# A change to a kernel

A Trainium2 kernel in Tile. Each change is traced through the code before it is run; then its result is given, and at the end why.

## The inputs

From the reference program:

~~~python
D_MODEL = 1024
BATCH = 1
SEQ = 256
DEPTH = 2
HEAD_DIM = 64
Q_BLOCK = 128
MIX_W = 256
N_BRANCH = 4
SB_HEADS = 4
NSA_HEADS = 4
NSA_GATES = 3
CMP_LEN = 32
CMP_STRIDE = 16
SEL_LEN = 64
SEL_TOPK = 16
WINDOW = 512
RET_HEADS = 4
RET_CHUNK = 128
GLA_HEADS = 4
GLA_DK = 32
GLA_DV = 64
GLA_LOWRANK = 16
GLA_TAU = 16.0
GLA_CHUNK = 64
PEER_HEADS = 8
N_KEYS = 128
N_EXPERTS = N_KEYS * N_KEYS
PEER_TOPK = 16
PEER_QDIM = 256
PEER_BLOCK = 128
DN_ALPHA = (2 * DEPTH) ** 0.25
DN_BETA = (8 * DEPTH) ** -0.25
LN_EPS = 1e-5
NEG = -1e30
IN_WIDTHS = (
    MIX_W, MIX_W, MIX_W,
    NSA_HEADS * HEAD_DIM,
    HEAD_DIM, HEAD_DIM, HEAD_DIM, HEAD_DIM, HEAD_DIM, HEAD_DIM,
    NSA_HEADS * NSA_GATES,
    MIX_W, MIX_W, MIX_W, MIX_W,
    GLA_HEADS * GLA_DK, GLA_HEADS * GLA_DK,
    GLA_HEADS * GLA_DV, GLA_HEADS * GLA_DV,
    GLA_LOWRANK,
    N_BRANCH * D_MODEL,
)
IN_TOTAL = sum(IN_WIDTHS)
kernel_name = 'hybrid_sb_nsa_ret_gla_peer_deepnorm'
def setup_inputs(seed: int = 0) -> dict:
    key = jax.random.key(seed)
    ks = jax.random.split(key, 24)
    f32 = jnp.float32
    L = DEPTH
    def nrm(k, shape, scale):
        return jax.random.normal(k, shape, f32) * scale
    return {
        'x': nrm(ks[0], (BATCH, SEQ, D_MODEL), 1.0),
        'ln_in_g': 1.0 + nrm(ks[1], (D_MODEL,), 0.02),
        'ln_in_b': nrm(ks[2], (D_MODEL,), 0.02),
        'w_in': nrm(ks[3], (L, D_MODEL, IN_TOTAL), D_MODEL ** -0.5),
        'nsa_cmp_pos': nrm(ks[4], (L, CMP_LEN, HEAD_DIM), 0.1),
        'nsa_cmp_wk': nrm(ks[5], (L, CMP_LEN * HEAD_DIM, HEAD_DIM), (CMP_LEN * HEAD_DIM) ** -0.5),
        'nsa_cmp_wv': nrm(ks[6], (L, CMP_LEN * HEAD_DIM, HEAD_DIM), (CMP_LEN * HEAD_DIM) ** -0.5),
        'ret_gn_g': 1.0 + nrm(ks[7], (L, MIX_W), 0.02),
        'ret_gn_b': nrm(ks[8], (L, MIX_W), 0.02),
        'gla_w_alpha': nrm(ks[9], (L, GLA_LOWRANK, GLA_HEADS * GLA_DK), GLA_LOWRANK ** -0.5),
        'gla_b_alpha': nrm(ks[10], (L, GLA_HEADS * GLA_DK), 0.1),
        'gla_norm_g': 1.0 + nrm(ks[11], (L, GLA_HEADS * GLA_DV), 0.02),
        'w_branch': nrm(ks[12], (L, N_BRANCH, MIX_W, D_MODEL), DN_BETA * MIX_W ** -0.5),
        'w_out': nrm(ks[13], (L, D_MODEL, D_MODEL), DN_BETA * D_MODEL ** -0.5),
        'ln1_g': 1.0 + nrm(ks[14], (L, D_MODEL), 0.02),
        'ln1_b': nrm(ks[15], (L, D_MODEL), 0.02),
        'peer_wq': nrm(ks[16], (L, D_MODEL, PEER_HEADS * PEER_QDIM), D_MODEL ** -0.5),
        'peer_keys': nrm(ks[17], (L, PEER_HEADS, 2, N_KEYS, PEER_QDIM // 2), (PEER_QDIM // 2) ** -0.5),
        'peer_u': nrm(ks[18], (L, N_EXPERTS, D_MODEL), D_MODEL ** -0.5),
        'peer_v': nrm(ks[19], (L, N_EXPERTS, D_MODEL), DN_BETA * PEER_HEADS ** -0.5),
        'ln2_g': 1.0 + nrm(ks[20], (L, D_MODEL), 0.02),
        'ln2_b': nrm(ks[21], (L, D_MODEL), 0.02),
    }
def setup_inputs(seed=0):
    import zlib
    import numpy as np
    out = dict(_drawn_inputs(seed))
    spreads = {}
    factors = {'nsa_cmp_pos': 5.289,
     'ret_gn_g': 25.381,
     'ret_gn_b': 25.373,
     'gla_w_alpha': 4.853,
     'gla_b_alpha': 8.0,
     'gla_norm_g': 24.595,
     'nsa_cmp_wk': 3.246}
    for name, (base, spread) in spreads.items():
        noise = np.random.default_rng([zlib.crc32(name.encode()), seed]).standard_normal(out[name].shape)
        drawn = base * np.exp(spread * noise) if base else spread * noise
        out[name] = jnp.asarray(drawn.astype(out[name].dtype))
    for name, factor in factors.items():
        out[name] = (out[name] * factor).astype(out[name].dtype)
    return out
~~~

## The kernel

This version passes the check below. Parts that the changes do not touch are left out, as marked.

~~~python
import math
from contextlib import ExitStack, nullcontext
import numpy as np
import concourse.bass as bass
import concourse.tile as tile
from concourse import mybir
from concourse._compat import with_exitstack
F32 = mybir.dt.float32
F32R = mybir.dt.float32r
F16 = mybir.dt.float16
I32 = mybir.dt.int32
U32 = mybir.dt.uint32
AF = mybir.ActivationFunctionType
ALU = mybir.AluOpType
AX = mybir.AxisListType
PSUM = bass.MemoryType.PSUM
P = 128
S = 256
D = 1024
ND = D // P
DEPTH = 2
ALPHA = (2 * DEPTH) ** 0.25
EPS = 1e-5
NEG = -1e30
NB = 128
RUNS = [16, 8, 5, 4, 3, 2, 2, 2] + [1] * 8
NCAND = sum(RUNS)
N_T = 18
PIECES = (((0, 512), (512, 1024)), ((0, 512), (512, 768), (768, 1024)))
GSCALE = 2.0 ** 15
TG = 64
TD = S - TG
NP = P // 2
AHEAD = 6
_parts = [
    ("glat", 9 * 128), ("ones", 128),
    ("sbmask", 128), ("sbbias", 128), ("negtri", 128), ("negones", 128),
    ("nd", 256), ("cmpb", 2 * 4 * 15), ("anyc", 2), ("sel", 128),
    ("ret", 4 * 256),
]
GROUPS = {"a": ("glat", "ones"), "b": ("sbmask", "sbbias", "negtri", "negones"),
          "c": ("nd", "cmpb", "anyc", "sel"), "d": ("ret",)}
COFF = {}
_o = 0
for _n, _w in _parts:
    COFF[_n] = (_o, _w)
    _o += _w
CWID = _o
def make_consts():
    c = np.zeros((P, CWID), np.float64)
    def put(name, a):
        o, w = COFF[name]
        c[: a.shape[0], o:o + w] = a.reshape(a.shape[0], w)
    i = np.arange(P)
    s_, t_ = i[:, None], i[None, :]
    strict = (s_ < t_).astype(np.float64)
    put("sbmask", strict)
    put("sbbias", np.where(strict > 0, 0.0, NEG))
    put("negtri", -(s_ >= t_).astype(np.float64))
    put("negones", -np.ones((P, P)))
    ret = np.zeros((P, 4, 256))
    for h in range(4):
        lg = math.log1p(-(2.0 ** (-5.0 - h)))
        dg = np.where(t_ >= s_, np.exp(lg * np.maximum(t_ - s_, 0)), 0.0) * 0.125
        ret[:, h, :128] = dg
        ret[:, h, 128:] = np.exp(lg * (t_ + 128 - s_)) * 0.125
    put("ret", ret)
    glat = np.zeros((P, 9, P))
    for j in range(7):
        m = 1 << j
        ref = (t_ // (2 * m)) * 2 * m + m - 1
        upper = (t_ // m) % 2 == 1
        glat[:, j] = np.where(upper, (s_ > ref) & (s_ <= t_), (s_ > t_) & (s_ <= ref)) / 16.0
    glat[:, 7] = (s_ > t_) / 16.0
    glat[:, 8] = (s_ <= t_) / 16.0
    put("glat", glat)
    cmpb = np.zeros((P, 2, 4, 15))
    for h in range(4):
        sl = 2.0 ** (-8.0 * (h + 1) / 4)
        for tb in range(2):
            dc = (i[:, None] + 128 * tb) - (np.arange(15)[None, :] * 16 + 31)
            cmpb[:, tb, h] = np.where(dc >= 0, -sl * dc, NEG)
    ts_ = np.arange(256)[None, :] - (i[:, None] + 128)
    put("nd", np.where(ts_ <= 0, ts_, 1e2 * NEG))
    put("cmpb", cmpb)
    put("anyc", np.stack([(i >= 31), np.ones(P)], axis=1).astype(np.float64))
    sel = np.zeros((15, 128))
    for h in range(4):
        for k in range(15):
            sel[k, h * 32 + k] = 1.0
    put("sel", sel)
    put("ones", np.ones((P, 128)))
    masks = np.zeros((P, 7, 64), np.int32)
# ... lines 94 to 97 left out
    iota = np.tile(np.arange(128, dtype=np.float32), (P, 1))
    small = np.concatenate([np.eye(P, dtype=np.float32), iota], axis=1)
    return c.astype(np.float32), masks.reshape(P, 7 * 64), small
def lay_out(x, ln_in_g, ln_in_b, w_in, nsa_cmp_pos, nsa_cmp_wk, nsa_cmp_wv, ret_gn_g, ret_gn_b,
            gla_w_alpha, gla_b_alpha, gla_norm_g, w_branch, w_out, ln1_g, ln1_b,
            peer_wq, peer_keys, peer_u, peer_v, ln2_g, ln2_b):
    A = lambda v: np.ascontiguousarray(np.asarray(v))
    w_in = A(w_in)
    L = w_in.shape[0]
# ... lines 107 to 139 left out
def trunk(ctx: ExitStack, tc: tile.TileContext, a: dict, out: bass.AP):
    nc = tc.nc
    L = a["wt"].shape[0]
    mm = nc.tensor.matmul
# ... lines 144 to 147 left out
    root = ctx.enter_context(tc.tile_pool(name="root", bufs=1))
    stream = ctx.enter_context(tc.tile_pool(name="stream", bufs=3))
    psr = ctx.enter_context(tc.tile_pool(name="psr", bufs=2, space=PSUM))
    psa = ctx.enter_context(tc.tile_pool(name="psa", bufs=2, space=PSUM))
    psb = [None]
    nx = [None, None]
    def open_nx(l):
        nx[1] = ExitStack()
        nx[0] = nx[1].enter_context(tc.tile_pool(name=f"nx{l}", bufs=1, side="right", reuse_waits="tile"))
    tiny = ctx.enter_context(tc.tile_pool(name="tiny", bufs=2))
    small = root.tile([P, 256], F32, name="small")
    identr = small[:, 0:128]
    iota = small[:, 128:256]
    onec = root.tile([P, 1], F32, name="onec")
    nc.vector.memset(onec, 1.0)
    mhalf = root.tile([P, 8], F32, name="mhalf")
    nc.vector.memset(mhalf, -0.5)
    row_ = root.tile([P, 1], F32, name="row_")
    x_sb = root.tile([P, 2, D], F32, name="x_sb")
    dram = ctx.enter_context(tc.tile_pool(name="dram", bufs=1, space=bass.MemoryType.DRAM))
    xh = root.tile([P, ND, S], F32R, name="xh")
    xl = root.tile([P, ND, S], F32R, name="xl")
    def bank(name):
        return psr.tile([P, 512], F32, tag="rot", name=name)
    def abank(name):
        return psa.tile([P, 512], F32, tag="att", name=name)
    def two(name):
        return psb[0].tile([P, 2, 512], F32, tag="two", name=name)
    def split(raw, hi, lo, pool=False):
        act(hi, raw, AF.Copy)
        if pool:
            nc.gpsimd.tensor_tensor(lo, raw, hi.bitcast(F32), op=ALU.subtract)
        else:
            last_lo[0] = tt(lo, raw, hi.bitcast(F32), op=ALU.subtract)
    last_lo, last_mm, ln_end = [None], [None], [None]
    def unit(src, shape=(P, D), pool=False, where=None, raws=None):
        raw = (raws or stream).tile(list(shape), F32, tag="raw", name="raw")
        nc.sync.dma_start(raw, src)
        hi = (where or stream).tile(list(shape), F32R, tag="hi", name="hi")
        lo = (where or stream).tile(list(shape), F32R, tag="lo", name="lo")
        split(raw, hi, lo, pool)
        return hi, lo
    def ahead(src, w, pool=False, ks_=range(4)):
        return [unit(src[k2], (P, 2, w), pool and k2 > 1, nx[0] if k2 == 3 else None) for k2 in ks_]
    def rows(us, o, w, ks_=(0, 1, 2, 3), tbs=(0, 1)):
        for tb in tbs:
            sl = slice(tb * P, (tb + 1) * P)
            for k2, (hi, lo) in zip(ks_, us):
                for j in range(2):
                    k = 2 * k2 + j
                    mm(o[:, tb, :w], xh[:, k, sl], hi[:, j, :], start=k == 0, stop=False)
                    mm(o[:, tb, :w], xh[:, k, sl], lo[:, j, :], start=False, stop=False)
                    last_mm[0] = mm(o[:, tb, :w], xl[:, k, sl], hi[:, j, :], start=False, stop=k == ND - 1)
    def three(o, ah, al, bh, bl, start, stop):
        mm(o, ah, bh, start=start, stop=False)
        mm(o, ah, bl, start=False, stop=False)
        return mm(o, al, bh, start=False, stop=stop)
    def tblock(src, o, pool=False, fresh=False):
        hi, lo = unit(src, (P, ND, P), pool)
        if fresh:
            for n, (w, x_) in enumerate(((hi, xh), (lo, xh), (hi, xl))):
                for k in range(ND):
                    last_mm[0] = mm(o, w[:, k, :], x_[:, k, :], start=n == 0 and k == 0, stop=n == 2 and k == ND - 1)
            return
        for k in range(ND):
            last_mm[0] = three(o, hi[:, k, :], lo[:, k, :], xh[:, k, :], xl[:, k, :], k == 0, k == ND - 1)
    def rsqrt_eps(var, shape, tag):
        v = tiny.tile(shape, F32, tag=tag + "v", name=tag + "v")
        nc.gpsimd.tensor_scalar(v, var, EPS, None, op0=ALU.add)
        nc.gpsimd.tensor_tensor(v, v, mhalf[:, :shape[1]], op=ALU.pow)
        return v
    def layer_norm(get, src, g_src, b_src, pool, last=None):
        g = pool.tile([P, D], F32, tag="lng", name="lng", bufs=1)
        b = pool.tile([P, D], F32, tag="lnb", name="lnb", bufs=1)
        for t_, s_ in ((g, g_src), (b, b_src)):
            nc.sync.dma_start(t_, bass.AP(tensor=s_.tensor, offset=s_.offset, ap=[[0, P], [1, D]]))
        def block(tb):
            st = tiny.tile([P, 4, 6], F32, tag="lnst", name="lnst")
            with tc.issue_after(ln_end[0].ins) if tb else nullcontext():
                for c0, c1 in PIECES[tb]:
                    r = get(tb, c0, c1)
                    for q in range(c0 // 256, c1 // 256):
                        nc.vector.bn_stats(st[:, q, :], r[:, 256 * q - c0:256 * q + 256 - c0])
            mv = tiny.tile([P, 2], F32, tag="lnmv", name="lnmv")
            nc.vector.bn_aggr(mv, st)
            rs = rsqrt_eps(mv[:, 1:2], [P, 1], "ln")
            for k in range(2):
                c = slice(k * 512, k * 512 + 512)
                xt = x_sb[:, tb, c]
                stt(xt, src[:, tb, c], mv[:, 0:1], g[:, c], op0=ALU.subtract, op1=ALU.mult)
                ln_end[0] = stt(xt, xt, rs, b[:, c], op0=ALU.mult, op1=ALU.add)
                if last is not None:
                    nc.sync.dma_start(last[tb * P:(tb + 1) * P, c], xt)
            def turn():
                with tc.issue_after(last_mm[0].ins) if last_mm[0] else nullcontext():
                    for k in range(2):
                        pt = abank("pt")
                        for i in range(4):
                            nc.tensor.transpose(pt[:, i * P:(i + 1) * P], x_sb[:, tb, (4 * k + i) * P:(4 * k + i + 1) * P], identr)
                        ptv = pt.rearrange("p (k t) -> p k t", k=4)
                        h_ = xh[:, 4 * k:4 * k + 4, tb * P:(tb + 1) * P]
                        l_ = xl[:, 4 * k:4 * k + 4, tb * P:(tb + 1) * P]
                        act(h_, ptv, AF.Copy)
                        tt(l_, ptv, h_.bitcast(F32), op=ALU.subtract)
            return turn
        return block
    def residual(y):
        def get(tb, c0, c1):
            xt = x_sb[:, tb, c0:c1]
            stt(xt, xt, ALPHA, y[tb][c0 // 512][:, c0 % 512:c0 % 512 + c1 - c0], op0=ALU.mult, op1=ALU.add)
            return xt
        return get, x_sb
    def natural(y, parts, first, last, tbs=(0, 1), at=None):
        for tb in tbs:
            sl = slice(tb * P, (tb + 1) * P)
            head = [(n, c0, c0 + 512) for n in range(len(parts) - 2 if last and tb == 0 else 0) for c0 in (0, 512)]
            for n, c0, c1 in head + [(n, *c) for c in PIECES[tb if last else 0] for n in range(len(head) // 2, len(parts))]:
# ... lines 265 to 268 left out
                mm(o, ah[:, sl], lo[:, c0:c1], start=False, stop=False, skip_group_check=True)
                last_mm[0] = mm(o, al[:, sl], hi[:, c0:c1], start=False, stop=last and n == len(parts) - 1, skip_group_check=True)
                if at and at[0] == (c0, n):
                    at[1]()
    def accumulators(es, name):
        py = es.enter_context(tc.tile_pool(name=name, bufs=1, space=PSUM, reuse_waits="tile"))
        return [[py.tile([P, 512], F32, name=f"y{tb}{h}") for h in range(2)] for tb in range(2)]
    def mixing(l, us, turn):
        with ExitStack() as es:
            mg = es.enter_context(tc.tile_pool(name=f"mg{l}", bufs=1, side="right"))
            mix = mg.tile([P, ND, S], F32, name="mix")
            mh = mg.tile([P, ND, S], F32R, name="mh")
            ml = mg.tile([P, ND, S], F32R, name="ml")
            eb = es.enter_context(ExitStack())
            psb[0] = eb.enter_context(tc.tile_pool(name=f"psb{l}", bufs=2, space=PSUM, reuse_waits="tile"))
            at = eb.enter_context(tc.tile_pool(name=f"at{l}", bufs=1, reuse_waits="tile"))
            tmp = eb.enter_context(tc.tile_pool(name=f"tmp{l}", bufs=1, reuse_waits="tile"))
            late = eb.enter_context(tc.tile_pool(name=f"late{l}", bufs=1, reuse_waits="tile"))
            last_exp = [None]
            tc.keep_in_program_order(nc.scalar.preload_act_table_set("natural_log_exp_and_others"))
            def proj(b0, dst, scale=1.0):
                n = dst.shape[1] if len(dst.shape) == 3 else 1
                o = []
                def step(j):
                    if j == 0:
                        o.append(bank("o_t"))
                    tblock(a["wt"][l, b0 + j], o[0][:, j * S:(j + 1) * S])
                    if j == n - 1:
                        act(dst, o[0][:, :n * S].rearrange("p (j t) -> p j t", j=n) if n > 1 else o[0][:, :S], AF.Copy, scale=scale)
                return [lambda j=j: step(j) for j in range(n)]
            def new(name, n=2):
                return at.tile([P, n, S] if n > 1 else [P, S], F32, name=name)
            v1 = at.tile([P, 2, 512], F32, name="v1")
            v2 = at.tile([P, 2, 412], F32, name="v2")
            def interleave(dense, thin, rate):
                due = 0.0
                for d in dense:
                    d()
                    due += rate
                    with tc.issue_after(last_mm[0].ins):
                        while due >= 1 and next(thin, 0) != 0:
                            due -= 1
                with tc.issue_after(last_mm[0].ins):
                    for _ in thin:
                        pass
            def silu(raw):
                sg = tmp.tile([P, 2, S], F32, tag="sg", name="sg")
                with tc.issue_after(last_exp[0].ins):
                    act(sg, raw, AF.Sigmoid)
                nc.gpsimd.tensor_tensor(raw, raw, sg, op=ALU.mult)
            oT = {}
            def out_split(n, src):
                hi = late.tile([P, 2, S], F32R, tag="oh", name="oh", bufs=3)
                lo = late.tile([P, 2, S], F32R, tag="ol", name="ol", bufs=3)
                split(src, hi, lo)
                oT[n] = (hi, lo)
            gates, ends = {}, {}
            def gate_steps(n, func=AF.Sigmoid):
                gates[n] = late.tile([P, ND, S], F32, tag="gates", name="gates", bufs=2)
                o = []
                def step(j):
                    if j % 2 == 0:
                        o.append(bank("o_m"))
                    tblock(a["wt"][l, N_T + 8 * n + j], o[-1][:, (j % 2) * S:(j % 2 + 1) * S])
                    if j % 2:
                        with tc.issue_after(last_exp[0].ins) if func is AF.Sigmoid else nullcontext():
                            act(gates[n][:, j - 1:j + 1, :], o[-1].rearrange("p (j t) -> p j t", j=2), func)
                return [lambda j=j: step(j) for j in range(ND)]
            first = []
            wo_us = []
            def merge(n):
                us = [unit(a["wbr"][l, n, c]) for c in range(2)]
                if n == 2:
                    wo_us.append(unit(a["wout"][l, 0]))
                oh, ol = oT[n]
                per = 2 if n == 2 else 4
# ... lines 345 to 366 left out
            def stick_breaking():
                ob = abank("ob")
                obv = ob.rearrange("p (j t) -> p j t", j=2)
                for hb in range(2):
# ... lines 371 to 377 left out
                    e = tmp.tile([P, 2, 384], F32, tag="sbe", name="sbe")
# ... lines 379 to 381 left out
                    sp = tmp.tile([P, 2, 384], F32, tag="sbsp", name="sbsp")
# ... lines 383 to 404 left out
            def nsa():
                blk = []
                for src, nm in ((kc0, "bk"), (vc0, "bv")):
                    b_ = at.tile([P, 16, 15], F32, name=nm)
                    sv = src.rearrange("p (b i j) -> p b i j", b=16, i=8)
                    for j in range(2):
                        rows = slice(64 * j, 64 * j + 64)
# ... lines 412 to 419 left out
                kcT = at.tile([P, 15], F32, name="kcT")
# ... lines 421 to 427 left out
                vc = at.tile([15, 64], F32, name="vc")
                act(vc, cv[:15, :64], AF.Copy)
                cr = abank("cr")
                mm(cr[:, :64], C("sel")[:15, :], vc, start=True, stop=True)
                vbd = at.tile([P, 2, P], F32, name="vbd")
                nc.vector.memset(vbd, 0.0)
# ... lines 434 to 437 left out
                E, O = ce[:, 0, :], ce[:, 1, :]
                pc = at.tile([P, 2, 4, 32], F32, name="pc")
# ... lines 440 to 453 left out
                mx = tiny.tile([P, 8], F32, tag="cmx", name="cmx")
# ... lines 455 to 457 left out
                sm = tiny.tile([P, 8], F32, tag="csm", name="csm")
# ... lines 459 to 468 left out
                pcT = at.tile([P, S], F32, name="pcT")
# ... lines 470 to 477 left out
                for br, kT in enumerate((ks, kw)):
                    pT = tmp.tile([P, 2, 4, S], F32, tag="w8", name="npT")
                    for tb in range(2):
                        w_ = (tb + 1) * P
                        sc = tmp.tile([P, 4, w_], F32, tag=f"w{2 * tb + 2}", name="nsc")
# ... lines 483 to 491 left out
                        mx = tiny.tile([P, 4], F32, tag="nmx", name="nmx")
                        nc.vector.tensor_reduce(mx, sc, axis=AX.X, op=ALU.max, negate=True)
                        sm = tiny.tile([P, 4], F32, tag="nsm", name="nsm")
# ... lines 495 to 511 left out
            def finish(n, og, sil_t, gi, bi):
# ... lines 513 to 516 left out
                y = tmp.tile([P, 2, S], F32, tag="fy", name="fy")
                ptv = pt.rearrange("p (c t) -> p c t", c=2)
                for c in range(2):
                    if bi is not None:
                        ts(y[:, c], ptv[:, c], chan[:, gi, c:c + 1], chan[:, bi, c:c + 1], op0=ALU.mult, op1=ALU.add)
                    else:
# ... lines 523 to 525 left out
            def retention():
# ... lines 527 to 529 left out
                for hb in range(2):
# ... lines 531 to 536 left out
                    w = tmp.tile([P, 2, 384], F32, tag="sbe", name="rw")
# ... lines 538 to 547 left out
                og = tmp.tile([P, 2, 4, 64], F32, tag="og", name="og")
                act(og, ov, AF.Copy)
                ogv = og.rearrange("p b h d -> p (b h) d")
                st = tiny.tile([P, 8, 6], F32, tag="rst", name="rst")
                mv = tiny.tile([P, 8, 2], F32, tag="rmv", name="rmv")
# ... lines 553 to 559 left out
            def gla():
# ... lines 561 to 565 left out
                e = tmp.tile([P, S], F32, tag="gae", name="gae")
# ... lines 567 to 569 left out
                ls = at.tile([P, 2, P], F32, name="ls")
                stt(ls.rearrange("p b k -> p (b k)"), x0[:, :S], 0.0, e, op0=ALU.min, op1=ALU.subtract)
                yield
                T = C("glat").rearrange("p (j t) -> p j t", j=9)
                qkf = [late.tile([P, 2, 8, P], F32, tag="gates", name=nm, bufs=2) for nm in ("qf", "kf")]
                qf, kf = ([t_[:, tb] for tb in range(2)] for t_ in qkf)
                for tb in range(2):
                    sl = slice(tb * P, (tb + 1) * P)
                    f = tmp.tile([P, 8, P], F32, tag="w4", name="gf")
# ... lines 579 to 587 left out
                atts = [at.tile([P, 4, P], F32, name=f"att{tb}") for tb in range(2)]
                atto = at.tile([P, 4, P], F32, name="atto")
                def upper(ap, j):
                    return ap.rearrange("p (g u r) -> p g u r", u=2, r=1 << j)[:, :, 1, :]
                def level(big, c0, tb, hs, j):
                    m = 1 << j
                    for hi_, h in enumerate(hs):
                        rows = slice(32 * h, 32 * h + 32)
                        mm(big[:, hi_, c0:c0 + 64].rearrange("p (g r) -> p g r", r=m), kf[tb][rows, j, :], upper(qf[tb][rows, j, :], j),
                           start=True, stop=True, tile_position=(32 * h, 0))
                def place(big, c0, tb, hs, j):
                    m = 1 << j
                    for hi_, h in enumerate(hs):
                        nc.vector.copy_predicated(upper(atts[tb][:, h, :], j), masks[:, j, :].rearrange("p (g r) -> p g r", r=m),
                                                  big[:, hi_, c0:c0 + 64].rearrange("p (g r) -> p g r", r=m))
# ... lines 603 to 638 left out
                sq = tmp.tile([P, 8, 64], F32, tag="w2", name="gsq")
                act(sq, o.rearrange("p (g d) -> p g d", g=8), AF.Square)
                ms = tiny.tile([P, 8], F32, tag="gms", name="gms")
# ... lines 642 to 644 left out
                og = tmp.tile([P, 2, 4, 64], F32, tag="og", name="og2")
# ... lines 646 to 657 left out
            def load_consts(k):
                o = COFF[GROUPS[k][0]][0]
                w = sum(COFF[n][1] for n in GROUPS[k])
                t_ = at.tile([P, w], F32, name="cs" + k)
                nc.sync.dma_start(t_, a["consts"][:, o:o + w])
                for n in GROUPS[k]:
                    cst[n] = t_[:, COFF[n][0] - o:COFF[n][0] - o + COFF[n][1]]
            C = lambda n: cst[n]
            ident = identr
            load_consts("a")
            wal = at.tile([16, P], F32, name="wal")
            nc.sync.dma_start(wal, a["walpha"][l])
            bal = at.tile([1, P], F32, name="bal")
            nc.sync.dma_start(bal, a["balpha"][l])
            masks = at.tile([P, 7, 64], I32, name="masks")
            nc.sync.dma_start(masks, a["masks"].rearrange("p (j t) -> p j t", j=7))
            chan = at.tile([P, 3, 2], F32, name="chan")
            nc.sync.dma_start(chan, a["chan"][l])
            lrT = at.tile([16, S], F32, name="lrT")
# ... lines 677 to 680 left out
            ng = at.tile([P, 2, 12], F32, name="ng")
# ... lines 682 to 688 left out
            pos = at.tile([P, 16], F32, name="pos")
            o1 = []
            def wide(k2):
                if k2 == 0:
                    o1.append(two("o_n"))
                rows([unit(a["wn1"][l, k2], (P, 2, 512))], o1[0], 512, (k2,))
                if k2 == 3:
                    act(v1, o1[0], AF.Copy)
            def halves():
                for t_, src, r0 in ((kc0, kv, 0), (vc0, kv, 64), (ks, kk, 0), (kw, kk, 64)):
                    for q in (0, 64):
                        nc.sync.dma_start(t_[q:q + 64, :], src[r0:r0 + 64, :])
                load_consts("d")
                for nm, tag in (("wk", "w8"), ("wv", "w4")):
                    wkv.append(tmp.tile([P, 16, 64], F32, tag=tag, name=nm))
                    nc.sync.dma_start(wkv[-1], a[nm][l])
            def loads():
                load_consts("b")
                load_consts("c")
                nc.sync.dma_start(pos, a["pos"][l])
            def both(f, g):
                return lambda: (f(), g())
# ... lines 711 to 716 left out
            def thin():
                for f in (gla, stick_breaking, nsa, retention):
                    yield from f()
                    if f is gla:
                        dense_3.extend(gate_steps(3, AF.Copy))
            dense_3 = []
            def all_dense():
                yield from dense
                assert dense_3
                yield from dense_3
            interleave(all_dense(), thin(), 1.25)
            silu(silg)
            silu(silr)
            with tc.issue_after(last_exp[0].ins):
                act(gates[3], gates[3], AF.Sigmoid)
            with tc.issue_after(last_mm[0].ins):
                ends[3]()
            run = lambda fs: [f() for f in fs]
# ... lines 735 to 739 left out
            run(g2[:4])
            with tc.issue_after(last_mm[0].ins):
                ends[2]()
            merge(1)
# ... lines 744 to 746 left out
            mg2 = es.enter_context(tc.tile_pool(name=f"mg2{l}", bufs=1, reuse_waits="tile"))
            y = accumulators(es, f"pyo{l}")
            wo = es.enter_context(tc.tile_pool(name=f"wo{l}", bufs=ND - 1, reuse_waits="tile"))
            wr = es.enter_context(tc.tile_pool(name=f"wr{l}", bufs=4, reuse_waits="tile"))
            ln = layer_norm(*residual(y), a["ln1_g"][l], a["ln1_b"][l], mg2)
            us = wo_us + [unit(a["wout"][l, k], pool=k % 2 == 1, where=wo, raws=wr) for k in range(1, ND)]
            parts = [(mh[:, k, :], ml[:, k, :], *us[k]) for k in range(ND)]
            us = ahead(a["wq0"][l], 512)
# ... lines 755 to 757 left out
    def experts(l, us, turn, last):
        with ExitStack() as es:
            ep = es.enter_context(tc.tile_pool(name=f"ep{l}", bufs=1, reuse_waits="tile"))
            eb = es.enter_context(ExitStack())
            i1T = ep.tile([P, S], F16, name="i1T")
            i2T = ep.tile([P, S], F16, name="i2T")
            gT = ep.tile([P, 2, S], F16, name="gT")
            ghi = ep.tile([P, S], F32, name="ghi")
            idx = ep.tile([P, NP], U32, name="idx")
            idxa = ep.tile([P, NP], U32, name="idxa")
            gate = ep.tile([P, NP], F32, name="gate")
            looked = dram.tile([P, NB, TG], F32, name=f"looked{l}")
            Q = NB // 4
            def expert_act(e2, B, pool):
                o = bank("o_u")
                for i in range(2):
                    tblock(a["u"][l, 2 * e2 + i], o[:, i * S:(i + 1) * S], pool and i == 1)
                ov = o.rearrange("p (j t) -> p j t", j=2)
                act(B[:, 2 * e2:2 * e2 + 2, :], ov[:, :, :TD], AF.Gelu)
                keep(e2, ov)
            def keep(e2, ov):
                if e2 % 2 == 0:
                    kept[0] = ep.tile([P, 4, TG], F32, tag="kept", name="kept", bufs=3)
                act(kept[0][:, 2 * (e2 % 2):2 * (e2 % 2) + 2, :], ov[:, :, TD:], AF.Gelu)
                if e2 % 2:
                    nc.scalar.dma_start(looked[:, 2 * e2 - 2:2 * e2 + 2, :], kept[0])
            kept = [None]
            with ExitStack() as es2:
                kp = es2.enter_context(tc.tile_pool(name=f"kp{l}", bufs=1, reuse_waits="tile"))
                tv = kp.tile([P, 2, 8, 2, 16], F32, name="tv")
                ti = kp.tile([P, 2, 8, 2, 16], U32, name="ti")
                steps = []
                def advance(budget):
                    with tc.issue_after(last_lo[0].ins):
                        while steps and budget > 0:
                            cost, f = steps.pop(0)
                            budget -= cost
                            f()
                def top16(v_, i_, s_, n, tag):
                    def first():
                        nc.vector.max(v_[:, 0:8], s_)
                        nc.vector.max_index(i_[:, 0:8], v_[:, 0:8], s_)
                    def second():
                        s2 = kp.tile([P, n], F32, tag=tag, name=tag, bufs=2)
                        nc.vector.match_replace(s2, v_[:, 0:8], s_, -3e38)
                        nc.vector.max(v_[:, 8:16], s2)
                        nc.vector.max_index(i_[:, 8:16], v_[:, 8:16], s2)
                    return [(0.4 if n > 64 else 0.25, first), (0.6 if n > 64 else 0.35, second)]
                psx = es2.enter_context(tc.tile_pool(name=f"psx{l}", bufs=1, space=PSUM, reuse_waits="tile"))
                o0 = psx.tile([P, 2, 512], F32, name="o_q0")
                later = []
                qs, kts = {}, {}
                def turn_q(tb):
                    pt = psx.tile([P, 512], F32, name=f"qt{tb}")
                    for j in range(4):
                        nc.tensor.transpose(pt[:, j * P:(j + 1) * P], qn[:, tb, j * P:(j + 1) * P], identr)
                    act(qs[0][:, tb], pt.rearrange("p (j t) -> p j t", j=4), AF.Copy)
                def scores(g):
                    for tb in range(2):
                        s_ = abank("s")
                        for j in range(4):
                            q = qs[0][:, tb, j, :] if g == 0 else qs[g][j // 2][:, j % 2, tb * P:(tb + 1) * P]
                            mm(s_[:, j * P:(j + 1) * P], q, kts[g][:, j, :], start=True, stop=True)
                        sc = kp.tile([P, 4, P], F32, tag="sc", name="sc", bufs=8)
                        act(sc, s_.rearrange("p (j n) -> p j n", j=4), AF.Copy)
                        for j in range(4):
                            h, p_ = (4 * g + j) // 2, j % 2
                            steps.extend(top16(tv[:, tb, h, p_, :], ti[:, tb, h, p_, :], sc[:, j, :], P, "s2"))
# ... lines 826 to 829 left out
                qn = kp.tile([P, 2, 512], F32, name="qn")
                qs[0] = kp.tile([P, 2, 4, P], F32, name="q0")
# ... lines 832 to 834 left out
                for g in range(4):
                    kts[g] = kp.tile([P, 4, P], F32, tag="kt", name="kt", bufs=3)
                    nc.sync.dma_start(kts[g], a["keys"][l, :, 4 * g:4 * g + 4, :])
                    qs.setdefault(g, [])
                    for jp in range(2 if g else 0):
                        o = bank("o_q")
                        for i in range(2):
                            tblock(a["wq"][l, 4 * (g - 1) + 2 * jp + i], o[:, i * S:(i + 1) * S], i == 1)
                            if later:
                                with tc.issue_after(last_mm[0].ins):
                                    later.pop(0)()
                            advance(1.3)
                        q = kp.tile([P, 2, S], F32, tag="q", name="q", bufs=3)
# ... lines 848 to 853 left out
                bp0 = eb.enter_context(tc.tile_pool(name=f"bp{l}", bufs=1, side="right", reuse_waits="tile"))
                B0 = bp0.tile([P, NB // 2, TD], F32, name="B0")
                rest = []
                tf = kp.tile([P, 2, 8, 2, 16], F32, name="tf")
                tfv = tf.rearrange("p b h s k -> p (b h) s k")
                tvv = tv.rearrange("p b h s k -> p (b h) s k")
                df = kp.tile([P, 16, 2, 16], F32, name="df")
                cv = kp.tile([P, 16, NCAND], F32, name="cv")
                bv = kp.tile([P, 16, 16], F32, name="bv")
                bp = kp.tile([P, 16, 16], U32, name="bp")
                mx = kp.tile([P, 16], F32, name="mx")
                full = lambda n: kp.tile([P, 16, 16], F32, name=n)
                pos, rank, f1, f2 = full("bpf"), full("rank"), full("f1"), full("f2")
                def prep():
                    nc.vector.tensor_copy(tf, ti)
                    tt(df[:, :, :, 1:16], tfv[:, :, :, 1:16], tfv[:, :, :, 0:15], op=ALU.subtract)
                def cand(dst, src, o, a0, na, nb_):
                    return lambda: tt(dst[:, :, o:o + na * nb_].rearrange("p g (i j) -> p g i j", i=na),
                                      src[:, :, 0, a0:a0 + na, None].to_broadcast([P, 16, na, nb_]),
                                      src[:, :, 1, None, 0:nb_].to_broadcast([P, 16, na, nb_]), op=ALU.add)
                rest.append((0.8, prep))
                o = 0
# ... lines 876 to 880 left out
                def softmax():
                    nc.vector.tensor_copy(mx, bv[:, :, 0])
                    tt(bv, bv, mx[:, :, None].to_broadcast([P, 16, 16]), op=ALU.subtract)
                    act(bv, bv, AF.Exp)
                    nc.vector.tensor_reduce(mx, bv, axis=AX.X, op=ALU.add)
                    nc.vector.reciprocal(mx, mx)
                    tt(bv, bv, mx[:, :, None].to_broadcast([P, 16, 16]), op=ALU.mult)
                def begin():
                    nc.vector.tensor_copy(pos, bp)
                    nc.vector.tensor_copy(f1, tfv[:, :, 0, 0:1].to_broadcast([P, 16, 16]))
                    nc.vector.tensor_copy(f2, tfv[:, :, 1, 0:1].to_broadcast([P, 16, 16]))
                    nc.vector.tensor_copy(rank, pos)
                def walk(src, acc, at_, diff):
                    def f():
                        d = kp.tile([P, 16, 16], F32, tag="walk", name="walk", bufs=4)
                        stt(d, src, float(at_), diff, op0=ALU.is_ge, op1=ALU.mult)
                        tt(acc, acc, d, op=ALU.add)
                    return f
                def run_of(at_, n):
                    def f():
                        d = kp.tile([P, 16, 16], F32, tag="walk", name="walkr", bufs=4)
                        ts(d, pos, float(at_), float(n), op0=ALU.is_ge, op1=ALU.mult)
                        tt(rank, rank, d, op=ALU.subtract)
                    return f
                def index():
                    g32 = kp.tile([P, S], F32, name="g32")
                    for src, dst in ((f1, i1T), (f2, i2T), (bv, g32)):
                        pt = abank("pt2")
                        for tb in range(2):
                            nc.tensor.transpose(pt[:, tb * P:(tb + 1) * P], src[:, 8 * tb:8 * tb + 8, :].rearrange("p h k -> p (h k)"), identr)
                        act(dst, pt[:, :S], AF.Copy, scale=GSCALE if src is bv else 1.0)
                    flat = lambda v: v[:, 8:16, :].rearrange("p h k -> p (h k)")
                    ef = kp.tile([P, P], F32, name="ef")
                    ei = kp.tile([P, 2, P], U32, name="ei")
# ... lines 915 to 940 left out
                while steps or later or rest:
# ... lines 942 to 945 left out
                    if later:
                        with tc.issue_after(last_mm[0].ins):
                            later.pop(0)()
                    advance(2.1)
# ... lines 950 to 955 left out
            ep2 = es.enter_context(tc.tile_pool(name=f"ep2{l}", bufs=1, reuse_waits="tile"))
            B1 = ep2.tile([P, NB // 2, TD], F32, name="B1")
            place = ep2.tile([P, 3 * TG], F32, name="place")
# ... lines 959 to 961 left out
            def fetch(n):
                t_ = ep2.tile([P, D], F32, tag="row", name="row", bufs=AHEAD)
                nc.gpsimd.indirect_dma_start(t_, None, a["v"], bass.IndirectOffsetOnAxis(ap=idx[:, n:n + 1], axis=0))
                rows_.append(t_)
            for n in range(AHEAD):
                fetch(n)
            H = NB // 2
            def masks_of(t8, sp):
                t0 = 8 * t8
                pairs = lambda v: v[:, t0:t0 + 8].rearrange("p (g t) -> p g t", t=2)[:, :, None, :].to_broadcast([P, 4, P, 2])
                m2 = sp.tile([P, 4, P, 2], F16, tag="m2", name="m2", bufs=2)
                me = sp.tile([P, 4, P, 2], F16, tag="me", name="me")
                mlo = sp.tile([P, 4, P, 2], F16, tag="mlo", name="mlo", bufs=2)
                mhi = sp.tile([P, 8, P], F16, tag="mhi", name="mhi", bufs=2)
                tt(me, iota2[:, None].to_broadcast([P, 4, P, 2]), pairs(i1T), op=ALU.is_equal)
                for t in range(8):
                    act(mhi[:, t, :], me[:, t // 2, :, t % 2], AF.Copy, scale=ghi[:, t0 + t:t0 + t + 1])
                tt(mlo, me, pairs(gT[:, 1, :]), op=ALU.mult)
                tt(m2, iota2[:, None].to_broadcast([P, 4, P, 2]), pairs(i2T), op=ALU.is_equal)
                return m2, mhi, mlo
            def spread(t8, ms, ready, pg):
                t0 = 8 * t8
                m2, mhi, mlo = ms
                o = pg.tile([P, 8, P], F32, tag="o_g", name="o_g")
                for t in range(8):
                    w = m2[:, t // 2, :, t % 2]
                    mm(o[:, t, :], w, mhi[:, t, :], start=True, stop=False)
                    last_mm[0] = mm(o[:, t, :], w, mlo[:, t // 2, :, t % 2], start=False, stop=True)
                ov = o.rearrange("p t i -> p i t")
                for B, c0, n in ((B0, 0, H), (B1, H, ready)):
                    if n:
                        bs = B[:, 0:n, t0:t0 + 8]
                        stt(bs, ov[:, c0:c0 + n, :], 1.0 / GSCALE, bs, op0=ALU.mult, op1=ALU.mult)
                if ready < H:
                    act(B1[:, ready:, t0:t0 + 8], ov[:, H + ready:, :], AF.Copy, scale=1.0 / GSCALE)
            with ExitStack() as es3:
                iota2 = ep2.tile([P, P, 2], F16, name="iota2")
                nc.vector.tensor_copy(iota2, iota[:, :, None].to_broadcast([P, P, 2]))
                sp = es3.enter_context(tc.tile_pool(name=f"sp{l}", bufs=1, reuse_waits="tile"))
                pg = es3.enter_context(tc.tile_pool(name=f"pg{l}", bufs=2, space=PSUM, reuse_waits="tile"))
                done, NT = 0, TD // 8
                ms = masks_of(0, sp)
                for e2 in range(Q):
                    o = bank("o_u")
                    for i in range(2):
                        tblock(a["u"][l, 2 * (Q + e2) + i], o[:, i * S:(i + 1) * S])
                    ov = o.rearrange("p (j t) -> p j t", j=2)
                    bs = B1[:, 2 * e2:2 * e2 + 2, :]
                    n = 8 * done
                    if n:
                        act(ov[:, :, :n], ov[:, :, :n], AF.Gelu)
                        tt(bs[:, :, :n], ov[:, :, :n], bs[:, :, :n], op=ALU.mult)
                    if n < TD:
                        act(bs[:, :, n:], ov[:, :, n:TD], AF.Gelu)
                    keep(Q + e2, ov)
                    upto = min(NT, -(-((e2 + 1) * NT) // (Q - 2)))
                    while done < upto:
                        spread(done, ms, 2 * e2 + 2, pg)
                        done += 1
                        ms = masks_of(done, sp) if done < NT else None
            y = accumulators(es, f"pye{l}")
            y0, yp = y
            gp = es.enter_context(tc.tile_pool(name=f"gp{l}", bufs=1, reuse_waits="tile"))
            acc = gp.tile([P, D], F32, name="acc")
            def lookup(g):
                w = gp.tile([P, 8], F32, tag="w", name="w", bufs=4)
                for n in range(8):
                    i_ = idxa[:, 8 * g + n:8 * g + n + 1]
                    nc.gpsimd.indirect_dma_start(w[:, n:n + 1], None, looked.rearrange("p b t -> (p b t)")[:, None],
                                                 bass.IndirectOffsetOnAxis(ap=i_, axis=0))
                ws.append(w)
            def use(n):
                t_, w = rows_[n], ws[n // 8]
                if n % 8 == 0:
                    tt(w, w, gate[:, n:n + 8], op=ALU.mult)
                if n == 0:
                    ts(acc, t_, w[:, 0:1], None, op0=ALU.mult)
                else:
                    stt(acc, t_, w[:, n % 8:n % 8 + 1], acc, op0=ALU.mult, op1=ALU.add)
            def pairs(upto):
                while used[0] < min(upto, NP):
                    n = used[0]
                    with tc.issue_after(last_lo[0].ins):
                        use(n)
                    used[0] += 1
                    if n + AHEAD < NP:
                        fetch(n + AHEAD)
                    if n % 8 == 4 and n // 8 + 2 < NP // 8:
                        lookup(n // 8 + 2)
            ws, used = [], [0]
            lookup(0)
            lookup(1)
            def acts(e2, pool):
                aw = pool.tile([P, 2, TD, 2], F32R, tag="aw", name="aw", bufs=3)
                split((B0, B1)[e2 // Q][:, 2 * (e2 % Q):2 * (e2 % Q) + 2, :], aw[:, :, :, 0], aw[:, :, :, 1])
                return aw
            def first_rows(c0, c1, b_, part, begin, end):
                aw, i, hi, lo = part
                o = y0[c0 // 512][:, c0 % 512:c0 % 512 + c1 - c0]
                mm(o, aw[:, i, :P, 0], hi[:, c0:c1], start=begin, stop=False, skip_group_check=True)
                mm(o, aw[:, i, :P, 1], hi[:, c0:c1], start=False, stop=False, skip_group_check=True)
                last_mm[0] = mm(o, aw[:, i, :P, 0], lo[:, c0:c1], start=False, stop=end, skip_group_check=True)
            def other_rows(c0, c1, b_, part, begin, end):
                aw, i, hi, lo = part
                o = yp[c0 // 512][:, c0 % 512:c0 % 512 + c1 - c0]
                w = aw[:, i, P:, :].rearrange("p t r -> p (t r)")
                mm(o, w, hi[:, c0:c1], start=begin, stop=False, skip_group_check=True)
                last_mm[0] = mm(o, w, lo[:, c0:c1], start=False, stop=end, skip_group_check=True)
            def parts_of(e2, pool, where):
                aw = acts(e2, pool)
                return [(aw, i, *unit(vd[2 * e2 + i], where=where)) for i in range(2)]
            def outputs(e2, pool, where):
                for i, p_ in enumerate(parts_of(e2, pool, where)):
                    for f in (first_rows, other_rows):
                        for c0 in (0, 512):
                            f(c0, c0 + 512, 2 * e2 + i, p_, e2 == 0 and i == 0, False)
            def ending(e2s, pool):
                parts = [p_ for e2 in e2s for p_ in parts_of(e2, pool, pool)]
                n_ = len(parts)
                order = [(n, c0) for n in range(n_ - 2) for c0 in (0, 512)] + [(n, c0) for c0 in (0, 512) for n in (n_ - 2, n_ - 1)]
                for n, c0 in order:
                    first_rows(c0, c0 + 512, 0, parts[n], False, n == n_ - 1)
                turn = ln(0)
                ys = pool.tile([P, D], F32, name="ys", bufs=1)
                for c0 in (0, 512):
                    for n in range(n_):
                        other_rows(c0, c0 + 512, 0, parts[n], False, n == n_ - 1)
                    for q in range(c0, c0 + 512, 256):
                        (act(ys[:, q:q + 256], yp[c0 // 512][:, q - c0:q - c0 + 256], AF.Copy) if q == c0 else
                         nc.vector.tensor_copy(ys[:, q:q + 256], yp[c0 // 512][:, q - c0:q - c0 + 256]))
                y[1] = [bank("y1") for h in range(2)]
                for src, sel in ((acc, place[:, :P]), (ys, place[:, TG:TG + P])):
                    for h in range(2):
                        last_mm[0] = mm(y[1][h], sel, src[:, 512 * h:512 * h + 512], start=src is acc, stop=src is ys)
                if last is None:
                    turn()
                return ln(1)
            vd = a["v"].rearrange("(b p) d -> b p d", p=P)[l * NB:(l + 1) * NB]
            es5 = es.enter_context(ExitStack())
            vp = es5.enter_context(tc.tile_pool(name=f"vp{l}", bufs=2))
            for e2 in range(Q):
                outputs(e2, vp, None)
                pairs(e2 - 2)
            es5.close()
            eb.close()
            if last is None:
                open_nx(l + 1)
            vq = es.enter_context(tc.tile_pool(name=f"vq{l}", bufs=4, side="right", reuse_waits="tile"))
            for e2 in range(Q, 2 * Q - 2):
                outputs(e2, vq, vq)
                pairs(Q - 3 + -(-(e2 - Q + 1) * 5 // 4))
            ln = layer_norm(*residual(y), a["ln2_g"][l], a["ln2_b"][l], vq, last)
            us = None if last is not None else ahead(a["wn2"][l + 1], 412)
            assert used[0] == NP
            return us, ending([2 * Q - 2, 2 * Q - 1], vq)
    with ExitStack() as es0:
        p0 = es0.enter_context(tc.tile_pool(name="p0", bufs=1))
        xin = p0.tile([P, 2, D], F32, name="xin")
        load = lambda tb: [nc.sync.dma_start(xin[:, tb, k * 512:(k + 1) * 512], a["x"][tb * P:(tb + 1) * P, k * 512:(k + 1) * 512]) for k in range(2)]
        load(0)
        ln0 = layer_norm(lambda tb, c0, c1: xin[:, tb, c0:c1], xin, a["ln_in_g"], a["ln_in_b"], p0)
        nc.sync.dma_start(small, a["small"])
        each = p0.tile([P, P], F32, name="each")
        nc.gpsimd.tensor_tensor(each, identr, iota, op=ALU.mult)
        nc.vector.tensor_reduce(row_, each, axis=AX.X, op=ALU.add)
        ts(row_, row_, -float(P - TG), None, op0=ALU.add)
        open_nx(0)
        us = ahead(a["wn2"][0], 412, True, (0,))
        load(1)
        ln0(0)()
        us += ahead(a["wn2"][0], 412, True, (1, 2, 3))
        with tc.issue_after(ln_end[0].ins):
            turn = ln0(1)
    for l in range(L):
        us, turn = experts(l, *mixing(l, us, turn), out if l == L - 1 else None)
def kernel(**inputs):
    import concourse.bacc as _bacc
    from concourse.bass_utils import run_bass_kernel_spmd as _run
    nc = _bacc.Bacc("TRN2", target_bir_lowering=False, num_devices=1)
    arrays, args = {}, {}
    for name, v in lay_out(**inputs).items():
        arrays[f"in_{name}_dram"] = v
        args[name] = nc.dram_tensor(f"in_{name}_dram", v.shape, mybir.dt.from_np(v.dtype), kind="ExternalInput").ap()
    out = nc.dram_tensor("out_0_dram", (S, D), F32, kind="ExternalOutput").ap()
    with tile.TileContext(nc) as tc:
        trunk(tc, args, out)
    r = _run(nc, [arrays], core_ids=[0])
    return r.results[0]["out_0_dram"].reshape(1, S, D)
~~~

## The check

Each version is built for the chip and then run in the instruction-level simulator with its race detector on. The run must end, and the outputs must be finite and agree with the reference within bounds. A version can fail by a data race, a semaphore race, a deadlock, NaN or inf, wrong values, a read of memory that it has not written, or a refusal by the build. The simulator fills memory that was never written with NaN and refuses most reads of bytes that still belong to an earlier tile. Tile gives a tile its slot at its first write; tiles of one tag take their slots in the order in which the code first writes them, while other ready work may be reordered; a deadlock over slots is found when the kernel is built.

## Change 1, to the kernel above

~~~diff
--- before.py
+++ after.py
@@ -31,7 +31,7 @@
 TG = 64
 TD = S - TG
 NP = P // 2
-AHEAD = 6
+AHEAD = 4
 _parts = [
     ("glat", 9 * 128), ("ones", 128),
     ("sbmask", 128), ("sbbias", 128), ("negtri", 128), ("negones", 128),
@@ -1022,6 +1022,7 @@
             y = accumulators(es, f"pye{l}")
             y0, yp = y
             gp = es.enter_context(tc.tile_pool(name=f"gp{l}", bufs=1, reuse_waits="tile"))
+            vr = es.enter_context(tc.tile_pool(name=f"vr{l}", bufs=3, reuse_waits="tile"))
             acc = gp.tile([P, D], F32, name="acc")
             def lookup(g):
                 w = gp.tile([P, 8], F32, tag="w", name="w", bufs=4)
@@ -1052,7 +1053,7 @@
             lookup(0)
             lookup(1)
             def acts(e2, pool):
-                aw = pool.tile([P, 2, TD, 2], F32R, tag="aw", name="aw", bufs=3)
+                aw = pool.tile([P, 2, TD, 2], F32R, tag="aw", name="aw")
                 split((B0, B1)[e2 // Q][:, 2 * (e2 % Q):2 * (e2 % Q) + 2, :], aw[:, :, :, 0], aw[:, :, :, 1])
                 return aw
             def first_rows(c0, c1, b_, part, begin, end):
@@ -1069,7 +1070,7 @@
                 last_mm[0] = mm(o, w, lo[:, c0:c1], start=False, stop=end, skip_group_check=True)
             def parts_of(e2, pool, where):
                 aw = acts(e2, pool)
-                return [(aw, i, *unit(vd[2 * e2 + i], where=where)) for i in range(2)]
+                return [(aw, i, *unit(vd[2 * e2 + i], where=where, raws=(None, vr)[i])) for i in range(2)]
             def outputs(e2, pool, where):
                 for i, p_ in enumerate(parts_of(e2, pool, where)):
                     for f in (first_rows, other_rows):
@@ -1092,7 +1093,8 @@
                 y[1] = [bank("y1") for h in range(2)]
                 for src, sel in ((acc, place[:, :P]), (ys, place[:, TG:TG + P])):
                     for h in range(2):
-                        last_mm[0] = mm(y[1][h], sel, src[:, 512 * h:512 * h + 512], start=src is acc, stop=src is ys)
+                        with tc.issue_after(last_mm[0].ins):
+                            last_mm[0] = mm(y[1][h], sel, src[:, 512 * h:512 * h + 512], start=src is acc, stop=src is ys)
                 if last is None:
                     turn()
                 return ln(1)
@@ -1101,7 +1103,7 @@
             vp = es5.enter_context(tc.tile_pool(name=f"vp{l}", bufs=2))
             for e2 in range(Q):
                 outputs(e2, vp, None)
-                pairs(e2 - 2)
+                pairs(e2 - 4)
             es5.close()
             eb.close()
             if last is None:
@@ -1109,7 +1111,7 @@
             vq = es.enter_context(tc.tile_pool(name=f"vq{l}", bufs=4, side="right", reuse_waits="tile"))
             for e2 in range(Q, 2 * Q - 2):
                 outputs(e2, vq, vq)
-                pairs(Q - 3 + -(-(e2 - Q + 1) * 5 // 4))
+                pairs(Q - 5 + -(-(e2 - Q + 1) * 5 // 4))
             ln = layer_norm(*residual(y), a["ln2_g"][l], a["ln2_b"][l], vq, last)
             us = None if last is not None else ahead(a["wn2"][l + 1], 412)
             assert used[0] == NP
~~~

### Trace

1. The hunks in order.
 - `AHEAD = 6` becomes 4: the `row` tag of `ep2` has 4 slots of [P, 1024] F32, 4096 B each, and the prefetch distance changes with it.
 - A new SBUF pool `vr`, `bufs=3`, opens on the left after `gp`.
 - `aw` loses `bufs=3`, so it takes the pool's count: 2 in `vp`, 4 in `vq`.
 - `parts_of` takes `raw` from `stream` for i=0 and from `vr` for i=1.
 - The four `y1` matmuls in `ending` each get an `issue_after` on the previous matmul.
 - `pairs(e2 - 2)` becomes `pairs(e2 - 4)`.
 - `Q - 3` becomes `Q - 5` in the later `pairs`.

2. Prefetch ring. `for n in range(AHEAD): fetch(n)` fills rows 0 to 3. `use(0)` reads row 0, then `fetch(4)` takes its slot; `use(1)` then `fetch(5)`. In the middle, `use(30)` is followed by `fetch(34)`, which needs the slot of row 30, already read. At the end, `n + AHEAD < NP` gives `use(59)`, `fetch(63)`, and `use(60)` fetches nothing. Does `use(n)` ever need a row not yet fetched? Row n is fetched at use n-4, earlier in the code, so it does not. Each fetch writes the entire row before `use` reads it.

3. Lookups. `lookup(0)` and `lookup(1)` run first; at n=4 `lookup(2)`, at n=12 `lookup(3)`, and at n=44 `lookup(7)`. `use(56)` reads `ws[7]`, written in code order 12 uses earlier. With four `w` slots, `lookup(4)` at n=20 takes the slot of group 0, whose last use was n=7. No cycle: for its slot, the fetch after each use waits on that earlier use. The indirect DMAs are on GpSimd, where the Trainium skill's DMA page puts indirect DMA.

4. Does the schedule still satisfy `assert used[0] == NP`? With Q=32, the first loop has e2=0 calling `pairs(-4)`, doing nothing; e2=5 calls `pairs(1)`; e2=31 calls `pairs(27)`. In the second loop e2=32 gives 27+2=29, e2=46 gives 27+19=46, and e2=60 gives 27+37=64. At e2=61 it is 27+38=65, clipped by `min(upto, NP)`. The count reaches 64, so the assertion holds.

5. The `vr` raw ring. `raw = (raws or stream).tile(...)`: `None` falls to `stream`, i=1 goes to `vr`. The DMA writes the whole [P, 1024] tile, then `act(hi, raw, AF.Copy)` and the subtraction on VectorE read it. Part 3's raw waits for the split of part 0 in that ring; that split depends on slots of `hi` and `lo`, freed by earlier matmuls. No later raw is needed by an earlier matmul. SBUF is legal for both the DMA and the engines. The access is ordered by Tile's tracked dependencies.

6. `aw` with two slots in `vp`. e2=0 takes slot 0, e2=1 slot 1, e2=2 slot 0 after the matmuls of e2=0. Each `outputs` call holds one `aw`, so two slots suffice. In `ending`, `parts` holds two `aw` and four hi/lo pairs against four slots each in `vq`: sufficient.

7. The `issue_after` edges. `ys` is filled after `other_rows`, whose last matmul is `last_mm[0]` when the first `y1` matmul is traced. The edge points from an earlier matmul to a later one on TensorE, then each `y1` matmul follows the previous. No edge points backwards; start flags and banks are unaltered. Closed by the order of tracing.

8. Space while `vp` is open, bytes per partition.
 - Root: 1024 + 3·32 + 3·8192 = 25696.
 - `stream`: 3 tags × 3 × 4096 = 36864.
 - `tiny`: near 1344.
 - `ep`: 512+512+1024+1024+3·256+3·1024 = 6912.
 - `ep2`: `B1` 64·192·4 = 49152, `place` 768, `row` 4·4096 = 16384, `iota2` 512: 66816.
 - `gp`: 4096+128 = 4224. `vr`: 12288. `B0`: 49152. `vp`: 2·3072 = 6144.
 The total is 209440. The Trainium skill's SBUF page gives 224 KiB less 16 KiB of descriptor scratch, about 208 KiB, or 212992. This phase fits by about 3.5 KiB.

9. Space while `vq` is open. `es5.close()` and `eb.close()` free `vp` and `B0`, but `vr` and `ep2` belong to `es` and stay. The left part is 25696+36864+1344+6912+66816+4224+12288 = 154144. In `vq`, `bufs=4`:
 - `aw` 4·3072 = 12288 (a [P, 2, 192, 2] F32R tile is 3072 B);
 - `hi` 16384 and `lo` 16384;
 - `lng`, `lnb`, `ys` 4096 each with bufs=1.
 That is 57344, giving 211488. This fits for the last layer by only 1504 B.

10. In layer 0 `last is None`, so `open_nx(l + 1)` opens another pool on the right before `vq`. `ahead(a["wn2"][l + 1], 412)` places the hi and lo of k2=3 there: [P, 2, 412] is 3296 B each, 6592 B. The total becomes 218080, above 212992 by 5088 B. Does the old code fit by the same sum? Its `row` was 24576, it had no `vr`, and `aw` was 9216: 218080 + 8192 - 12288 - 3072 = 210912, which fits with 2080 B left. So the limit agrees with the passing code, and the change adds 7168 B to this phase.

11. Could a left-out line lower the sum? Omitted lines can add tiles to `stream`, `tiny` or `ep2`, and the printed tiles are all needed. `tiny` is an estimate, yet even without it the sum is 216736, still above. The order of left and right pools does not alter the sum, since both share one partition.

12. Forecast: rings, lookups, pair counts and matmul edges close. The fault met first is allocation in layer 0's second output phase, about 5 KB over per partition, at build and on every schedule. The remaining doubt is that the usable figure is given as approximate.

Verdict before the run: the build refuses it (chance of passing: 30 in 100).

### Result

The version was refused by the build.

~~~text
ValueError: Not enough space for pool "vq0" with 56 kb per partition, max_allocated=0 in MemoryType.SB. There was 49.4375 kb per partition left
  Pool allocated at kernel.py:1111
  line 1149, in kernel: trunk(tc, args, out)
~~~

## Trying a fix

Step 10 found it: `vq0` asks 56 KiB, its 57344 bytes, and 49.4375 KiB (50624) is left, so 6720 are missing against its 5088. A repair must free 6720; cutting `vr` by two 4096-byte slots frees 8192 and keeps `aw` and the separate raw ring.

~~~diff
--- before.py
+++ after.py
@@ -1023,5 +1023,5 @@
             y0, yp = y
             gp = es.enter_context(tc.tile_pool(name=f"gp{l}", bufs=1, reuse_waits="tile"))
-            vr = es.enter_context(tc.tile_pool(name=f"vr{l}", bufs=3, reuse_waits="tile"))
+            vr = es.enter_context(tc.tile_pool(name=f"vr{l}", bufs=1, reuse_waits="tile"))
             acc = gp.tile([P, D], F32, name="acc")
             def lookup(g):
~~~

With one slot in `vr`, 50624 + 8192 = 58816 bytes stand against the 57344 of `vq0`, so 1472 remain; the `vp` phase only gains room. Each odd raw now waits for the split of the odd raw before it, whose `hi` and `lo` slots are freed by earlier matmuls, so no cycle forms. A race or ordering fault hidden by the refusal is the remaining risk, and a modest one. Chance of passing: 86 in 100.

The patched version passed the check.

The run confirms the forecast: `vq0` now fits, and no fault was hidden behind the refusal under the check; the patched version was not run on a chip. The patch cures the fault. It gives up overlap in `vr`, where each odd raw load now waits for the split of the odd raw before it, while the rest of the change stays. Cutting `aw` to fewer slots in `vq` together with one `vr` slot fewer is another place to save; no run tested that.

## Why change 1 failed

The rule, that a pool must fit in what the open pools leave, comes from the message. `vq0` opens while `ep2` and the new `vr` still hold their space and `open_nx(l + 1)` has just taken more on the right.

Before the change `vq0` needed 54272 B and, by the same sum, had 54720 B left: a margin of 448 B protected these lines. One `vr` slot in place of three leaves 1472 B.

On a chip. The build refuses this version, so no program exists and nothing reaches a chip.

The trace in hindsight. The forecast was right. Steps 9 and 10 decided it: the 57344 B for `vq` is exact and the failing pool is the one named.

Step 10 "above 212992 by 5088 B" is false: the overrun is 6720 B. Step 10 "fits with 2080 B left" is false: the margin was 448 B. Step 12 "about 5 KB over per partition" repeats the first of these figures and is false with it. If the limit is 212992 B, the totals 218080 and 210912 of step 10 are each 1632 B short as well. Likely cause: "3296 B each, 6592 B" undercounts `nx`, because `ahead(a["wq0"][l], 512)` shares its `hi` and `lo` tags, which would make 4096 B each, 8192 B, and so account for 1600 B of the 1632 B missing; the lines that would confirm this are left out. With 8192 B for `nx`, the "1504 B" of step 9 would be 1472 B.

The message prints what was left for `vq0`, which settles the doubt of step 12 for this pool, though it does not print the limit itself. The lookups, pair counts, `aw` slots and matmul edges of steps 2 to 4, 6 and 7 stand unchanged in the patched version, which passed; the ring of step 5 passed with one `vr` slot instead of three.

To carry over. When a change adds a pool or drops a tag's `bufs`, recount that pool and every pool opened while it is still live, giving the tag the pool's own count and each shared tag its widest tile.
